# A change to a kernel

A Trainium2 kernel in raw Bass. Each change is traced through the code before it is run; then its result is given, and at the end why.

## The inputs

From the reference program:

~~~python
D_MODEL = 1024
BATCH = 1
SEQ = 512
DEPTH = 1
CHUNK = 64
PLE_DIM = 256
SB_HEADS = 8
SB_HEAD_DIM = 64
SB_WIDTH = SB_HEADS * SB_HEAD_DIM
SGU_GROUPS = 8
SGU_WIDTH = 512
SGU_GROUP_DIM = SGU_WIDTH // SGU_GROUPS
SGU_BLOCK = 128
QBLK = 128
N_EXPERTS = 32
TOP_K = 4
D_EXPERT = 1024
SWIGLU_ALPHA = 1.702
SWIGLU_LIMIT = 7.0
MOE_BLOCK = 128
EPS = 1e-6
SPLITS = (SB_WIDTH, SB_WIDTH, SB_WIDTH, SGU_WIDTH, SGU_WIDTH, D_MODEL, D_MODEL)
IN_COLS = sum(SPLITS)
kernel_name = 'hybrid_stickbreak_sgu_moe_block'
_drawn_inputs = setup_inputs
def setup_inputs(seed: int = 0) -> dict:
    key = jax.random.key(seed)
    ks = jax.random.split(key, 24)
    f32 = jnp.float32
    nrm = lambda k, shape, s: jax.random.normal(k, shape, f32) * s
    gain = lambda k, shape: 1.0 + 0.02 * jax.random.normal(k, shape, f32)
    return {
        'x': jax.random.normal(ks[0], (BATCH, SEQ, D_MODEL), f32),
        'p': jax.random.normal(ks[1], (DEPTH, BATCH, SEQ, PLE_DIM), f32),
        'g_mix': gain(ks[2], (DEPTH, D_MODEL)),
        'w_in': nrm(ks[3], (DEPTH, D_MODEL, IN_COLS), D_MODEL ** -0.5),
        'w_out_a': nrm(ks[4], (DEPTH, SB_WIDTH, D_MODEL), SB_WIDTH ** -0.5),
        'w_out_b': nrm(ks[5], (DEPTH, SGU_WIDTH, D_MODEL), SGU_WIDTH ** -0.5),
        'w_out': nrm(ks[6], (DEPTH, D_MODEL, D_MODEL), D_MODEL ** -0.5),
        'sgu_norm': gain(ks[7], (DEPTH, SGU_WIDTH)),
        'sgu_w': nrm(ks[8], (DEPTH, SGU_GROUPS, SGU_BLOCK, SGU_BLOCK), SGU_BLOCK ** -0.5),
        'sgu_b': 1.0 + 0.02 * jax.random.normal(ks[9], (DEPTH, SGU_GROUPS, SGU_BLOCK), f32),
        'g_moe': gain(ks[10], (DEPTH, D_MODEL)),
        'w_router': nrm(ks[11], (DEPTH, D_MODEL, N_EXPERTS), D_MODEL ** -0.5),
        'b_router': nrm(ks[12], (DEPTH, N_EXPERTS), 0.01),
        'w1': nrm(ks[13], (DEPTH, N_EXPERTS, D_MODEL, 2 * D_EXPERT), D_MODEL ** -0.5),
        'b1': nrm(ks[14], (DEPTH, N_EXPERTS, 2 * D_EXPERT), 0.02),
        'w2': nrm(ks[15], (DEPTH, N_EXPERTS, D_EXPERT, D_MODEL), D_EXPERT ** -0.5),
        'b2': nrm(ks[16], (DEPTH, N_EXPERTS, D_MODEL), 0.02),
        'g_ple': gain(ks[17], (DEPTH, D_MODEL)),
        'w_ple_gate': nrm(ks[18], (DEPTH, D_MODEL, D_MODEL), D_MODEL ** -0.5),
        'w_ple_proj': nrm(ks[19], (DEPTH, PLE_DIM, D_MODEL), PLE_DIM ** -0.5),
        'g_final': gain(ks[20], (D_MODEL,)),
    }
def setup_inputs(seed=0):
    import zlib
    import numpy as np
    out = dict(_drawn_inputs(seed))
    spreads = {}
    factors = {'b1': 6.145, 'b2': 7.048, 'g_ple': 45.33, 'g_final': 8.691}
    for name, (base, spread) in spreads.items():
        noise = np.random.default_rng([zlib.crc32(name.encode()), seed]).standard_normal(out[name].shape)
        drawn = base * np.exp(spread * noise) if base else spread * noise
        out[name] = jnp.asarray(drawn.astype(out[name].dtype))
    for name, factor in factors.items():
        out[name] = (out[name] * factor).astype(out[name].dtype)
    return out
~~~

## The kernel

This version passes the check below. Parts that the changes do not touch are left out, as marked.

~~~python
from contextlib import ExitStack
import concourse.bass as bass
from concourse import mybir
ALU = mybir.AluOpType
ACT = mybir.ActivationFunctionType
F32 = mybir.dt.float32
BF16 = mybir.dt.bfloat16
I32 = mybir.dt.int32
U32 = mybir.dt.uint32
AX_X = mybir.AxisListType.X
P = 128
EPS = 1e-6
SWIGLU_ALPHA = 1.702
SWIGLU_LIMIT = 7.0
TOP_K = 4
SLOTS = 64
SGU_CHUNK = 64
def hybrid_block(nc, x, p, g_mix, w_in, w_out_a, w_out_b, w_out, sgu_norm, sgu_w, sgu_b, g_moe, w_router,
                 b_router, w1, b1, w2, b2, g_ple, w_ple_gate, w_ple_proj, g_final, out, dbg=None):
    T, D = x.shape[1], x.shape[2]
    NT = T // P
    KD = D // P
    WIDTH = w_out_a.shape[1]
    KW = WIDTH // P
    HD = 64
    HP = WIDTH // (2 * HD)
    GROUPS = sgu_w.shape[1]
    E = w_router.shape[2]
    DE = w2.shape[2]
    PLE = p.shape[3]
    KP = PLE // P
    MAX_BLOCKS = (E * (SLOTS - 1) + T * TOP_K) // SLOTS
    NG = MAX_BLOCKS + 1
    ROWS = T + SLOTS
    CH = KD * WIDTH
    assert CH == 4096 and D == 1024 and DE == 1024 and NT == 4 and E == 32
    with ExitStack() as ctx:
        def sb(name, shape, dt=F32):
            return ctx.enter_context(nc.sbuf_tensor(name, shape, dt))
        def sem(name):
            return ctx.enter_context(nc.semaphore(name))
        c_rows = nc.dram_tensor("c_rows", (T, D), F32).ap()
        acc_rows = nc.dram_tensor("acc_rows", (ROWS, D), F32).ap()
        acc_halves = acc_rows.rearrange("r (h n) -> (r h) n", h=2)
        arena = sb("arena", [P, 11 * CH])
        def chunk(i, lo=0, n=CH):
            return arena[:, i * CH + lo:i * CH + lo + n]
        w1_buf = [[arena[:, (2 * e + b) * 2 * CH:(2 * e + b + 1) * 2 * CH].rearrange("p (k n) -> p k n", k=KD)
                   for b in range(2)] for e in range(2)]
        w2lo_buf = [chunk(8 + e).rearrange("p (k n) -> p k n", k=4) for e in range(2)]
        w2hi_buf = chunk(10).rearrange("p (k n) -> p k n", k=4)
        aT = chunk(0).rearrange("p (k t) -> p k t", k=KD)
        gateB = chunk(1).rearrange("p (k t) -> p k t", k=KD)
# ... lines 54 to 97 left out
        gate_tab = sb("gate_tab", [P, NG])
        cum_i = sb("cum_i", [P, E + 1], I32)
        g_idx = sb("g_idx", [SLOTS, 1], I32)
        s_idx = sb("s_idx", [P, 1], I32)
        g_moe_bc = xg
        ATT = (NT + 3 + 2 + 1) * P
# ... lines 104 to 119 left out
        cum_f = sb("cum_f", [P, E + 1])
        base64 = sb("base64", [P, E])
        zeros_e = sb("zeros_e", [P, E])
        posm = sb("posm", [P, NT, E])
        pos = sb("pos", [P, NT * TOP_K])
        pos_i = sb("pos_i", [P, 3, NT * TOP_K], I32)
        pos_f = sb("pos_f", [P, 2, NT * TOP_K])
        tab_t = xT[:, 0:2, :]
        ps = ctx.enter_context(nc.psum_tensor("ps", [P, 8, 512], F32))
        s = {n: sem(n) for n in (
            "x_in", "small_in", "g_bc_in", "wm_in", "bias_in", "x_again", "const_dve", "const_pool", "ident_ok",
            "sq_done", "rms_ok", "sqrt_done", "xn_ok", "xT_tr", "aT_act", "aT_dve", "wm_tr", "wmT_ok",
            "unit_done", "evac_act", "evac_dve", "z_done", "tri_done",
            "abs_ok", "ln_ok", "exp_ok", "sp_ok", "sp_masked", "w_ok", "w_masked",
            "ln_stats", "ln_std", "vs_ok", "ob_ok", "ob_tmp", "merged_ok", "oa_ok",
            "h_ok", "h_sq", "h_var", "h_std", "c_ok", "c_tr", "cT_ok", "logit_done", "c_written", "acc_done",
            "top_ok", "gexp_ok", "mask_ok", "rank_done", "route_ok", "table_done", "tables_ok",
            "dve_step", "act_step", "pool_step", "bias_ok",
            "w2hi_in", "tx_done", "xg_in", "xT_ok", "hA_done", "hB_done", "glu_ok", "sig_ok", "act_ok",
            "tA_done", "actT_ok", "mm2lo_done", "y_done", "y_ok", "y_free", "sel_ok", "moe_step", "tx_turn", "dma_turn",
            "ple_in", "acc_in", "p_tr", "pT_ok", "t_sq", "t_var", "t_std", "hn_ok", "hn_tr", "hnT_act", "hnT_dve",
            "pg_done", "pg_sig", "h2_ok", "f_sq", "f_var", "f_std", "out_ok", "out_written",
        )}
        w1_in = [[sem(f"w1_in_{e}{b}") for b in range(2)] for e in range(2)]
        w2lo_in = [sem(f"w2lo_in_{e}") for e in range(2)]
        ring_in = {c: sem(f"ring_in_{c}") for c in (2, 3, 6, 7)}
        GROUP_BUF = {"q": 2, "k": 3, "v": 6, "vs": 7, "u": 2, "ga0": 3, "ga1": 6, "gb0": 7, "gb1": 2,
                     "woa": 3, "wob": 2, "wo0": 7, "wo1": 6}
        LOAD_ORDER = ["q", "k", "v", "vs", "u", "ga0", "ga1", "gb0", "gb1", "woa", "wo1", "wo0", "wob"]
        COLS = {"q": 0, "k": 1, "v": 2, "u": 3, "vs": 4, "ga0": 5, "ga1": 6, "gb0": 7, "gb1": 8}
        fill = [(g, j) for g in ("vs", "u", "ga0", "ga1", "gb0", "gb1") for j in range(4)]
        units = [(g, j) for g in ("q", "k", "v") for j in range(4)]
        pe_plan = [("unit", u) for u in units]
        PER = len(fill) // HP // 2
        for hp in range(HP):
            pe_plan.append(("z", hp))
            pe_plan += [("unit", u) for u in fill[2 * PER * hp:2 * PER * hp + PER]]
            pe_plan.append(("tri", hp))
            pe_plan += [("unit", u) for u in fill[2 * PER * hp + PER:2 * PER * (hp + 1)]]
            pe_plan.append(("unit", ("out", hp)))
            if hp == 2:
                pe_plan += [("unit", ("sv", j)) for j in range(GROUPS // 2)]
            if hp == 0:
# ... lines 163 to 165 left out
        MIX_UNITS = len(units)
        units += [("wo", j) for j in range(2 * NT)]
        ON_ACT = ("q", "v", "vs", "u", "ga0", "ga1", "gb0", "gb1", "out")
        evac_of, counts = {}, {"evac_act": 0, "evac_dve": 0}
        for u in units:
            e = "evac_act" if u[0] in ON_ACT else "evac_dve"
            counts[e] += 1
            evac_of[u] = (e, counts[e])
        unit_no = {u: i + 1 for i, u in enumerate(units)}
        def unit_bank(u):
            return ps[:, 6 + (unit_no[u] - 1) % 2, :]
# ... lines 177 to 186 left out
        def ring_wait(eng, g):
            eng.wait_ge(ring_in[GROUP_BUF[g]], ring_count[g])
        OFF = {0: 0, 1: 512, 3: 896, 2: 1024}
        w_in_v = w_in[0].rearrange("(k p) n -> p k n", p=P)
        def ring_view(g, k=KD):
            return chunk(GROUP_BUF[g]).rearrange("p (k n) -> p k n", k=k)
        x_v = x[0].rearrange("(t p) d -> p t d", p=P)
        out_v = out[0].rearrange("(t p) d -> p t d", p=P)
        w1_v = w1[0].rearrange("e (k p) n -> p e k n", p=P)
        w2_v = w2[0].rearrange("e (k p) n -> p e k n", p=P)
        wg = w1_buf[0][0]
        wproj = chunk(2, 0, 2048).rearrange("p (k n) -> p k n", k=KP)
        p_sb = chunk(2, 2048, 1024).rearrange("p (t c) -> p t c", t=NT)
# ... lines 200 to 206 left out
        pp = chunk(3, 1024, 1024)
        acc_in = [sem(f"acc_in_{t}") for t in range(NT)]
        block = ctx.enter_context(nc.Block())
        @block.sync
        def _(sp):
            for t in range(NT):
                sp.dma_start(xs[:, t, :], x_v[:, t, :]).then_inc(s["x_in"], 16)
            with nc.allow_non_contiguous_dma(reason="gains by feature on partitions: 20 kB once"):
                sp.dma_start(g_mix_c[:], g_mix[0].rearrange("(k p) -> p k", p=P)).then_inc(s["small_in"], 16)
                sp.dma_start(sgu_g_c[:], sgu_norm[0].rearrange("(k p) -> p k", p=P)).then_inc(s["small_in"], 16)
# ... lines 217 to 223 left out
            def load_group(g):
                if prev_in_buf[g]:
                    sp.wait_ge(s["unit_done"], unit_no[last_unit[prev_in_buf[g]]])
                if g in COLS:
                    src = w_in_v[:, :, COLS[g] * WIDTH:(COLS[g] + 1) * WIDTH]
                elif g in ("woa", "wob"):
                    w = w_out_a if g == "woa" else w_out_b
                    src = w[0].rearrange("(k p) n -> p k n", p=P)
                else:
                    n = int(g[2])
                    src = w_out[0].rearrange("(k p) n -> p k n", p=P)[:, 4 * n:4 * n + 4, :]
                dst = ring_view(g, src.shape[1])
                sp.dma_start(dst, src).then_inc(ring_in[GROUP_BUF[g]], 16)
            for g in LOAD_ORDER[:4]:
                load_group(g)
            sp.dma_start(g_moe_bc[:], g_moe[0:1, :].to_broadcast([P, D])).then_inc(s["g_bc_in"], 16)
            for i in range(3):
                sp.dma_start(bias_f32[32 * i:32 * i + 32, 0:2 * DE], b1[0]).then_inc(s["bias_in"], 16)
                sp.dma_start(bias_f32[32 * i:32 * i + 32, 2 * DE:3 * DE], b2[0]).then_inc(s["bias_in"], 16)
            for g in LOAD_ORDER[4:-1]:
                load_group(g)
            sp.wait_ge(s["unit_done"], unit_no[("out", HP - 1)])
            for t in range(NT):
                sp.dma_start(xs[:, t, :], x_v[:, t, :]).then_inc(s["x_again"], 16)
            load_group(LOAD_ORDER[-1])
            def load_expert(e, par, w1a_free, w1b_free, w2lo_free, w2hi_free):
                w1a_free()
                sp.dma_start(w1_buf[par][0], w1_v[:, e, :, 0:DE]).then_inc(w1_in[par][0], 16)
                w1b_free()
                sp.dma_start(w1_buf[par][1], w1_v[:, e, :, DE:2 * DE]).then_inc(w1_in[par][1], 16)
                w2lo_free()
                sp.dma_start(w2lo_buf[par], w2_v[:, e, 0:4, :]).then_inc(w2lo_in[par], 16)
                w2hi_free()
                sp.dma_start(w2hi_buf, w2_v[:, e, 4:8, :]).then_inc(s["w2hi_in"], 16)
            load_expert(0, 0,
                        lambda: sp.wait_ge(s["merged_ok"], KD),
                        lambda: sp.wait_ge(s["unit_done"], unit_no[("wob", KD - 1)]),
                        lambda: sp.wait_ge(s["unit_done"], unit_no[("wob", KD - 1)]),
                        lambda: sp.wait_ge(s["ob_ok"], GROUPS // 2))
            def h_left():
                sp.wait_ge(s["unit_done"], len(units))
                sp.wait_ge(s["acc_done"], 16 * (NT + 1))
                sp.wait_ge(s["c_ok"], NT)
            cum1 = [None]
            def first_done():
                cum1[0] = sp.value_load(cum_i[0:1, 1:2], min_val=1, max_val=MAX_BLOCKS)
                sp.wait_ge(s["y_done"], cum1[0])
            load_expert(1, 1, h_left, lambda: None,
                        lambda: sp.wait_ge(s["tables_ok"], 1), first_done)
            with sp.Fori(1, E // 2) as i:
                for par in range(2):
                    two_back = sp.value_load(cum_i[0:1, bass.ds(2 * i + par - 1, 1)], min_val=1, max_val=MAX_BLOCKS)
                    one_back = sp.value_load(cum_i[0:1, bass.ds(2 * i + par, 1)], min_val=1, max_val=MAX_BLOCKS)
                    load_expert(2 * i + par, par,
                                lambda: sp.wait_ge(s["hA_done"], two_back),
                                lambda: sp.wait_ge(s["hB_done"], two_back),
                                lambda: sp.wait_ge(s["mm2lo_done"], two_back),
                                lambda: sp.wait_ge(s["y_done"], one_back))
            e30 = sp.value_load(cum_i[0:1, E - 1:E], min_val=1, max_val=MAX_BLOCKS)
            sp.wait_ge(s["hA_done"], e30)
            sp.dma_start(w1_buf[0][0], w_ple_gate[0].rearrange("(k p) n -> p k n", p=P)).then_inc(s["ple_in"], 16)
            sp.wait_ge(s["hB_done"], e30)
            sp.dma_start(wproj, w_ple_proj[0].rearrange("(k p) n -> p k n", p=P)).then_inc(s["ple_in"], 16)
            sp.dma_start(p_sb, p[0, 0].rearrange("(t p) d -> p t d", p=P)).then_inc(s["ple_in"], 16)
            sp.dma_start(gf_bc, g_final.rearrange("(a d) -> a d", a=1).to_broadcast([P, D])).then_inc(s["ple_in"], 16)
            nb = sp.value_load(cum_i[0:1, E:E + 1], min_val=1, max_val=MAX_BLOCKS)
            sp.wait_ge(s["acc_done"], 16 * (NT + 1) + nb * 16)
            for t in range(NT):
                sp.dma_start(hf[:, t, :], acc_rows[t * P:(t + 1) * P, :]).then_inc(acc_in[t], 16)
            for t in range(NT):
                sp.wait_ge(s["out_ok"], t + 1)
                sp.dma_start(out_v[:, t, :], outs_sb[:, t, :]).then_inc(s["out_written"], 16)
            sp.wait_ge(s["out_written"], 16 * NT)
        @block.tensor
        def _(pe):
            def wait_unit_bank(u):
                n = unit_no[u]
                if n > 2:
                    e, c = evac_of[units[n - 3]]
                    pe.wait_ge(s[e], c)
# ... lines 304 to 315 left out
            def product_T(u, w, j, rhs, nk):
                for k in range(nk):
                    last = pe.matmul(unit_bank(u), w[:, k, j * P:(j + 1) * P], rhs[:, k, :],
                                     start=(k == 0), stop=(k == nk - 1))
                return last
            def unit(u):
                g, j = u
                wait_unit_bank(u)
                if g in ("q", "k", "u", "ga0", "ga1", "gb0", "gb1"):
                    if j == 0:
                        ring_wait(pe, g)
                    last = product_T(u, ring_view(g), j, aT, KD)
                elif g in ("v", "vs"):
                    if j == 0:
                        ring_wait(pe, g)
                    w = ring_view(g)
                    for k in range(KD):
                        last = pe.matmul(unit_bank(u), aT[:, k, j * P:(j + 1) * P], w[:, k, :],
                                         start=(k == 0), stop=(k == KD - 1))
                elif g == "out":
                    pe.wait_ge(s["w_masked"], 2 * (j + 1))
                    for t in range(NT):
                        for i in range(2):
                            last = pe.matmul(unit_bank(u)[HD * i:HD * i + HD, t * P:],
                                             v[:, t, (2 * j + i) * HD:(2 * j + i + 1) * HD],
                                             att_e[i][:, OFF[t]:OFF[t] + (NT - t) * P],
                                             start=(t == 0), stop=(t == NT - 1), skip_group_check=True)
                elif g == "sv":
                    pe.wait_ge(s["vs_ok"], NT)
                    pe.wait_ge(s["wmT_ok"], 1)
                    for t in range(NT):
                        for i in range(2):
                            last = pe.matmul(unit_bank(u)[64 * i:64 * i + 64, t * P:(t + 1) * P],
                                             vs[:, t, (2 * j + i) * 64:(2 * j + i + 1) * 64],
                                             wmT[:, 2 * j + i, :], start=True, stop=True, skip_group_check=True)
                elif g == "woa":
                    if j == 0:
                        ring_wait(pe, g)
                        e, c = evac_of[("out", HP - 1)]
                        pe.wait_ge(s[e], c)
                    last = product_T(u, ring_view(g, KW), j, oaT, KW)
                elif g == "wob":
                    if j == 0:
                        ring_wait(pe, g)
                        pe.wait_ge(s["ob_ok"], GROUPS // 2)
                    last = product_T(u, ring_view(g, KW), j, obT, KW)
                else:
                    t, n = j // 2, j % 2
                    if j == 0:
# ... lines 365 to 372 left out
            for kind, a in pe_plan:
                if kind == "unit":
                    unit(a)
                elif kind == "z":
                    e, c = evac_of[("q", a)]
                    pe.wait_ge(s[e], c)
                    e, c = evac_of[("k", a)]
                    pe.wait_ge(s[e], c)
                    if a == 0:
                        pe.wait_ge(s["wmT_ok"], 1)
                    else:
                        pe.wait_ge(s["w_ok"], 2 * a)
                    for t in (0, 1, 3, 2):
                        for i in range(2):
                            z = ps[:, 3 * i:3 * i + 3, :].rearrange("p b n -> p (b n)")
                            last = pe.matmul(z[:, OFF[t]:OFF[t] + (NT - t) * P],
                                             kT[HD * i:HD * i + HD, a, t * P:(t + 1) * P],
                                             qT[HD * i:HD * i + HD, a, t * P:],
                                             start=(t != 3), stop=False, skip_group_check=True)
                    last.then_inc(s["z_done"], 1)
                elif kind == "tri":
                    for i in range(2):
                        pe.wait_ge(s["sp_masked"], 2 * a + i + 1)
                        z = ps[:, 3 * i:3 * i + 3, :].rearrange("p b n -> p (b n)")
                        sp_ = att_s[i]
                        for t in range(NT):
                            for t2 in range(t, NT):
                                n = (NT - t2) * P
                                end = OFF[t] + (NT - t) * P
                                last = pe.matmul(z[:, end - n:end], (tri if t2 == t else neg1)[:, :],
                                                 sp_[:, OFF[t2]:OFF[t2] + n], start=False, stop=(t2 == NT - 1),
                                                 skip_group_check=True)
                        last.then_inc(s["tri_done"], 1)
            def c_transposes(t):
                pe.wait_ge(s["c_ok"], t + 1)
                for k in range(KD):
                    last = pe.transpose(ps[:, k // 4, (k % 4) * P:(k % 4 + 1) * P], xs[:, t, k * P:(k + 1) * P],
                                        ident[:, :])
                last.then_inc(s["c_tr"], 1)
            def logits(t):
                pe.wait_ge(s["cT_ok"], t + 1)
                for k in range(KD):
                    last = pe.matmul(ps[:, 2, t * E:(t + 1) * E], cT[:, k, :], w_router_sb[:, k, :],
                                     start=(k == 0), stop=(k == KD - 1))
                last.then_inc(s["logit_done"], 1)
            def wo(t):
                unit(("wo", 2 * t))
                unit(("wo", 2 * t + 1))
# ... lines 421 to 432 left out
            for t in range(NT):
                for t2 in range(t + 1):
                    pe.matmul(ps[:, 3, t * E:(t + 1) * E], (upper_b if t2 == t else ones_b)[:, :], mask_b[:, t2, :],
                              start=(t2 == 0), stop=(t2 == t))
            for t in range(NT):
                last = pe.matmul(ps[:, 3, NT * E:(NT + 1) * E], ones_b[:, :], mask_b[:, t, :],
                                 start=(t == 0), stop=(t == NT - 1))
            last.then_inc(s["rank_done"], 1)
            pe.wait_ge(s["route_ok"], 1)
            for j in range(NT * TOP_K):
                last = pe.matmul(ps[:, 0, 0:2 * NG], route[:, j, 0:P], route[:, j, P:P + 2 * NG],
                                 start=(j == 0), stop=(j == NT * TOP_K - 1))
            last.then_inc(s["table_done"], 1)
            def x_transposes():
                for k in range(KD):
                    last = pe.transpose(ps[:, 3, k * SLOTS:(k + 1) * SLOTS], xg[0:SLOTS, k * P:(k + 1) * P],
                                        ident[0:SLOTS, 0:SLOTS])
                last.then_inc(s["tx_done"], 1)
            def act_transposes(b):
                for c in range(2):
                    last = pe.transpose(ps[:, 4 + b, c * P:(c + 1) * P], glu[:, b, c * P:(c + 1) * P], ident[:, :])
                last.then_inc(s["tA_done"], 1)
            pe.wait_ge(s["xg_in"], 16)
            x_transposes()
            def experts_block(g, e, par, i):
                pe.wait_ge(s["sel_ok"], e + 1)
                pe.wait_ge(s["xT_ok"], g + 1)
                for b in range(2):
                    pe.wait_ge(w1_in[par][b], 16 * (i + 1))
                    for half in range(2):
                        col = DE * b + 512 * half
                        pe.matmul(ps[64 * half:64 * half + 64, b, :], sel_cur[:, par, :], bias_sb[:, col:col + 512],
                                  start=True, stop=False, skip_group_check=True)
                    for k in range(KD):
                        for half in range(2):
                            last = pe.matmul(ps[64 * half:64 * half + 64, b, :], xT[:, k, :],
                                             w1_buf[par][b][:, k, 512 * half:512 * half + 512],
                                             start=False, stop=(k == KD - 1), skip_group_check=True)
                    last.then_inc(s["hA_done" if b == 0 else "hB_done"], 1)
                pe.wait_ge(s["xg_in"], 16 * g + 32)
                pe.sem_inc(s["tx_turn"], 1)
                x_transposes()
                for b in range(2):
                    pe.wait_ge(s["act_ok"], 2 * g + b + 1)
                    act_transposes(b)
                    pe.wait_ge(s["actT_ok"], 2 * g + b + 1)
                    if b == 0:
                        pe.wait_ge(w2lo_in[par], 16 * (i + 1))
                        pe.wait_ge(s["y_ok"], g + 1)
                        for half in range(2):
                            col = 2 * DE + 512 * half
                            pe.matmul(ps[64 * half:64 * half + 64, 2, :], sel_cur[:, par, :],
                                      bias_sb[:, col:col + 512], start=True, stop=False, skip_group_check=True)
                    else:
                        pe.wait_ge(s["w2hi_in"], 16 * (e + 1))
                    w2 = (w2lo_buf[par], w2hi_buf)[b]
                    for k in range(4):
                        for half in range(2):
                            last = pe.matmul(ps[64 * half:64 * half + 64, 2, :],
                                             actT[:, b, k % 2, 64 * (k // 2):64 * (k // 2) + 64],
                                             w2[:, k, 512 * half:512 * half + 512],
                                             start=False, stop=(b == 1 and k == 3), skip_group_check=True)
                    last.then_inc(s["mm2lo_done" if b == 0 else "y_done"], 1)
            with pe.Fori(0, E // 2) as i:
                for par in range(2):
                    e = 2 * i + par
                    first = pe.value_load(cum_i[0:1, bass.ds(e, 1)], min_val=0, max_val=MAX_BLOCKS)
                    end = pe.value_load(cum_i[0:1, bass.ds(e + 1, 1)], min_val=1, max_val=MAX_BLOCKS)
                    with pe.Fori(first, end) as g:
                        experts_block(g, e, par, i)
            pe.wait_ge(s["ple_in"], 64)
            for k in range(KP):
                for t in range(NT):
                    last = pe.transpose(ps[:, 6 + k, t * P:(t + 1) * P], p_sb[:, t, k * P:(k + 1) * P], ident[:, :])
            last.then_inc(s["p_tr"], 1)
            pe.wait_ge(s["pT_ok"], 1)
            def hn_transposes(t):
                pe.wait_ge(s["hn_ok"], t + 1)
                if t:
                    pe.wait_ge(s["hnT_act"], t)
                    pe.wait_ge(s["hnT_dve"], t)
                for k in range(KD):
                    last = pe.transpose(ps[:, k // 4, (k % 4) * P:(k % 4 + 1) * P], hn[t % 2][:, k * P:(k + 1) * P],
                                        ident[:, :])
                last.then_inc(s["hn_tr"], 1)
            def gate(t):
                if t:
                    pe.wait_ge(s["h2_ok"], t)
# ... lines 521 to 537 left out
        def _(act):
# ... lines 539 to 549 left out
            def evac(u):
# ... lines 551 to 553 left out
                if g == "q":
                    ins = act.activation(qT[:, j, :], bank, ACT.Copy, scale=float(HD) ** -0.5)
                elif g == "v":
                    ins = act.activation(v[:, j, :], bank, ACT.Copy)
                elif g == "out":
                    ins = act.activation(oaT[:, j, :], bank, ACT.Copy)
                elif g == "vs":
                    ins = act.activation(vs[:, j, :], bank, ACT.Gelu_apprx_tanh)
                elif g == "u":
                    ins = act.activation(uT[:, j, :], bank, ACT.Gelu_apprx_tanh)
                else:
                    if g == "gb0" and j == 0:
                        act.wait_ge(s["bias_ok"], 1)
                    dst = gateA if g[1] == "a" else gateB
                    ins = act.activation(dst[:, 4 * int(g[2]) + j, :], bank, ACT.Exp, scale=-1.0)
                ins.then_inc(s["evac_act"], 1)
            for kind, a in pe_plan:
                if kind == "unit" and a[0] in ON_ACT:
                    evac(a)
                elif kind == "z":
                    for i in range(2):
                        z = ps[:, 3 * i:3 * i + 3, :].rearrange("p b n -> p (b n)")
# ... lines 576 to 583 left out
                        act.activation(att_e[i], att_e[i], ACT.Ln, bias=1.0).then_inc(s["ln_ok"], 1)
                elif kind == "tri":
                    for i in range(2):
                        z = ps[:, 3 * i:3 * i + 3, :].rearrange("p b n -> p (b n)")
# ... lines 588 to 592 left out
            def square_h(t):
                act.wait_ge(s["h_ok"], 2 * (t + 1))
                act.activation(ps[:, 4:6, :].rearrange("p b n -> p (b n)"), h[:, t, :], ACT.Square,
                               accum_out=small[:, 20 + t:21 + t]).then_inc(s["h_sq"], 1)
                act.wait_ge(s["h_var"], t + 1)
                act.activation(small[:, 28 + t:29 + t], small[:, 24 + t:25 + t], ACT.Sqrt).then_inc(s["h_std"], 1)
            def cT_copy(t):
                act.wait_ge(s["c_tr"], t + 1)
                act.activation(cT[:, :, :].rearrange("p k t -> p (k t)"), ps[:, 0:2, :].rearrange("p b n -> p (b n)"),
                               ACT.Copy).then_inc(s["cT_ok"], 1)
# ... lines 603 to 615 left out
            def x_copy():
                act.activation(xT[:, :, :].rearrange("p k s -> p (k s)"), ps[:, 3, :], ACT.Copy).then_inc(s["xT_ok"], 1)
            act.wait_ge(s["tx_done"], 1)
            x_copy()
            n_all = act.value_load(cum_i[0:1, E:E + 1], min_val=1, max_val=MAX_BLOCKS)
            with act.Fori(0, n_all) as g:
                for b in range(2):
                    act.wait_ge(s["glu_ok"], 2 * g + b + 1)
                    act.activation(sig[:, b, :], glu[:, b, :], ACT.Sigmoid, scale=SWIGLU_ALPHA).then_inc(s["sig_ok"], 1)
                act.wait_ge(s["tx_done"], g + 2)
                x_copy()
                for b in range(2):
# ... lines 628 to 633 left out
            def square_f(t):
                act.wait_ge(acc_in[t], 16)
                act.activation(ps[:, 4:6, :].rearrange("p b n -> p (b n)"), hf[:, t, :], ACT.Square,
                               accum_out=small[:, 32 + t:33 + t]).then_inc(s["t_sq"], 1)
                act.wait_ge(s["t_var"], t + 1)
                act.activation(small[:, 40 + t:41 + t], small[:, 36 + t:37 + t], ACT.Sqrt).then_inc(s["t_std"], 1)
            def hnT_copy(t):
                act.wait_ge(s["hn_tr"], t + 1)
                for k in range(KD // 2):
                    last = act.activation(hnT[t % 2][:, k, :], ps[:, k // 4, (k % 4) * P:(k % 4 + 1) * P], ACT.Copy,
                                          scale=g_ple_c[:, k:k + 1])
                last.then_inc(s["hnT_act"], 1)
# ... lines 646 to 662 left out
        def _(dve):
            done = [0]
            def link(ins):
                done[0] += 1
                ins.then_inc(s["dve_step"], 1)
                dve.wait_ge(s["dve_step"], done[0])
# ... lines 669 to 678 left out
            for k in range(1, KD, 2):
                dve.tensor_scalar(aT[:, k, :], ps[:, k, :], g_mix_c[:, k:k + 1], None, ALU.mult).then_inc(s["aT_dve"], 1)
            dve.wait_ge(s["wm_tr"], 1)
            link(dve.tensor_copy(wmT[:, :, :].rearrange("p g t -> p (g t)"),
# ... lines 683 to 707 left out
            def sigmoid(u):
                g, j = u
                e, c = evac_of[u]
                dve.wait_ge(s[e], c)
                gt = (gateA if g[1] == "a" else gateB)[:, 4 * int(g[2]) + j, :]
                link(dve.tensor_scalar(gt, gt, 1.0, None, ALU.add))
                link(dve.reciprocal(gt, gt))
            for kind, a in pe_plan:
# ... lines 716 to 719 left out
                elif kind == "unit" and a == ("vs", 3):
                    dve.wait_ge(s["evac_act"], evac_of[a][1])
                    for t in range(NT):
                        link(dve.bn_stats(bn6[:, t, :], vs[:, t, :]))
                        link(dve.bn_aggr(bn2[:, t, :], bn6[:, t, :]))
                    dve.tensor_scalar(small[:, 8:12], bn2[:, :, 1], EPS, None, ALU.add).then_inc(s["ln_stats"], 1)
                elif kind == "ln":
                    dve.wait_ge(s["ln_std"], 1)
# ... lines 728 to 755 left out
            for t in range(NT):
                link(dve.tensor_tensor(lg[:, t, :], ps[:, 2, t * E:(t + 1) * E], b_router_bc[:, :], ALU.add))
                link(dve.max(top_v[:, t, :], lg[:, t, :]))
                link(dve.max_index(top_i[:, t, :], top_v[:, t, :], lg[:, t, :]))
            dve.tensor_scalar(nmax[:, :], top_v[:, :, 0], -1.0, None, ALU.mult).then_inc(s["top_ok"], 1)
            link(dve.tensor_copy(top_f[:, :, :], top_i[:, :, :]))
            dve.wait_ge(s["const_pool"], 1)
# ... lines 763 to 817 left out
            STEPS = 10
            def experts_block(g):
                for b in range(2):
                    hh = ps[:, b, :].rearrange("p (n two) -> p n two", two=2)
                    dve.wait_ge(s["hA_done" if b == 0 else "hB_done"], g + 1)
                    dve.tensor_scalar(glu[:, b, :], hh[:, :, 0], SWIGLU_LIMIT, None, ALU.min).then_inc(s["glu_ok"], 1)
                    dve.tensor_scalar(lin[:, b, :], hh[:, :, 1], SWIGLU_LIMIT, -SWIGLU_LIMIT, ALU.min,
                                      ALU.max).then_inc(s["moe_step"], 1)
                    dve.wait_ge(s["sig_ok"], 2 * g + b + 1)
                    dve.tensor_tensor(glu[:, b, :], glu[:, b, :], sig[:, b, :], ALU.mult).then_inc(s["moe_step"], 1)
                    dve.wait_ge(s["moe_step"], 4 * g + 2 * b + 2)
                    dve.scalar_tensor_tensor(out=glu[:, b, :], in0=lin[:, b, :], scalar=1.0, in1=glu[:, b, :],
                                             op0=ALU.add, op1=ALU.mult).then_inc(s["act_ok"], 1)
                dve.wait_ge(s["y_done"], g + 1)
                dve.wait_ge(s["acc_done"], 16 * g + 16 * (NT + 1))
                dve.tensor_scalar(y_sb[:, :], ps[:, 2, :], gate_tab[:, bass.ds(g, 1)], None,
                                  ALU.mult).then_inc(s["y_ok"], 1)
# ... lines 835 to 844 left out
            def norm_f(t):
                dve.wait_ge(s["t_sq"], t + 1)
                dve.tensor_scalar(small[:, 36 + t:37 + t], small[:, 32 + t:33 + t], 1.0 / D, EPS, ALU.mult,
                                  ALU.add).then_inc(s["t_var"], 1)
                dve.wait_ge(s["t_std"], t + 1)
                link(dve.reciprocal(small[:, 62:63], small[:, 40 + t:41 + t]))
                dve.tensor_scalar(hn[t % 2], hf[:, t, :], small[:, 62:63], None, ALU.mult).then_inc(s["hn_ok"], 1)
            def hnT_copy(t):
                dve.wait_ge(s["hn_tr"], t + 1)
                for k in range(KD // 2, KD):
                    last = dve.tensor_scalar(hnT[t % 2][:, k, :], ps[:, k // 4, (k % 4) * P:(k % 4 + 1) * P],
                                             g_ple_c[:, k:k + 1], None, ALU.mult)
                last.then_inc(s["hnT_dve"], 1)
# ... lines 858 to 877 left out
        def _(pool):
            done = [0]
            def link(ins):
                done[0] += 1
                ins.then_inc(s["pool_step"], 1)
                pool.wait_ge(s["pool_step"], done[0])
            link(pool.memset(ident[:], 0.0))
            pool.affine_select(out=ident[:], in_=ident[:], pattern=[[-1, P]], compare_op=ALU.not_equal, fill=1.0,
                               base=0, channel_multiplier=1).then_inc(s["ident_ok"], 1)
            pool.memset(neg1[:], -1.0)
            pool.memset(tri[:], -1.0)
# ... lines 889 to 891 left out
            link(pool.affine_select(out=tri[:], in_=tri[:], pattern=[[-1, P]], compare_op=ALU.is_ge, fill=0.0,
                                    base=0, channel_multiplier=1))
            link(pool.affine_select(out=upper_b[:], in_=upper_b[:], pattern=[[1, P]], compare_op=ALU.is_gt, fill=0.0,
                                    base=0, channel_multiplier=-1))
            for j in range(3):
                v_ = sel_sb[32 * j:32 * j + 32, :]
                link(pool.affine_select(out=v_, in_=v_, pattern=[[-1, E + 1]], compare_op=ALU.not_equal, fill=1.0,
                                        base=0, channel_multiplier=1))
            link(pool.iota(iota_i[:], pattern=[[1, NG]], base=0, channel_multiplier=0))
            link(pool.iota(pad_i[:, 0:NT], pattern=[[P, NT]], base=1, channel_multiplier=1))
            for half in range(2):
                sl = slice(64 * half, 64 * half + 64)
                link(pool.iota(pad_i[sl, 4:5], pattern=[[1, 1]], base=2 * T + 2, channel_multiplier=2))
                link(pool.iota(pad_i[sl, 5:6], pattern=[[1, 1]], base=half - 2, channel_multiplier=0))
            pool.tensor_copy(tok1_f[:, :], pad_i[:, 0:NT])
            link(pool.tensor_copy(pad_c[:, :], pad_i[:, 4:6]))
# ... lines 908 to 910 left out
            for j in (1, 2):
                for r in range(j, 3):
                    rows = slice(32 * r, 32 * r + 32)
                    link(pool.tensor_tensor(bias_f32[rows, :], bias_f32[rows, :], bias_sb[rows, :], ALU.subtract))
                    link(pool.tensor_copy(bias_sb[rows, :], bias_f32[rows, :]))
            pool.sem_inc(s["bias_ok"], 1)
            pool.dma_start(acc_rows[T:ROWS, :], x[0, 0:SLOTS, :]).then_inc(s["acc_done"], 16)
            def mask_diagonals(a):
                for t in range(NT):
                    d = a[:, OFF[t]:OFF[t] + P]
                    last = pool.affine_select(out=d, in_=d, pattern=[[1, P]], compare_op=ALU.is_gt, fill=0.0,
                                              base=0, channel_multiplier=-1)
                return last
            for hp in range(HP):
                for i in range(2):
                    pool.wait_ge(s["sp_ok"], 2 * hp + i + 1)
                    mask_diagonals(att_s[i]).then_inc(s["sp_masked"], 1)
                for i in range(2):
                    pool.wait_ge(s["w_ok"], 2 * hp + i + 1)
                    mask_diagonals(att_e[i]).then_inc(s["w_masked"], 1)
            for t in range(NT):
                pool.wait_ge(s["h_ok"], 2 * (t + 1))
                pool.dma_start(acc_rows[t * P:(t + 1) * P, :], h[:, t, :]).then_inc(s["acc_done"], 16)
                pool.wait_ge(s["c_ok"], t + 1)
                pool.dma_start(c_rows[t * P:(t + 1) * P, :], xs[:, t, :]).then_inc(s["c_written"], 16)
            def gather():
                pool.indirect_dma_start(out=xg[0:SLOTS, :], out_offset=None, in_=c_rows,
                                        in_offset=bass.IndirectOffsetOnAxis(ap=g_idx[:, 0:1], axis=0),
                                        ).then_inc(s["xg_in"], 16)
            pool.wait_ge(s["tables_ok"], 1)
            link(pool.tensor_copy(g_idx[:, :], tok_idx[0:SLOTS, 0:1]))
            pool.wait_ge(s["c_written"], 16 * NT)
            gather()
            base = done[0]
            n_all = pool.value_load(cum_i[0:1, E:E + 1], min_val=1, max_val=MAX_BLOCKS)
            with pool.Fori(0, n_all) as g:
                pool.wait_ge(s["tx_done"], g + 1)
                pool.tensor_copy(g_idx[:, :], tok_idx[0:SLOTS, bass.ds(g + 1, 1)]).then_inc(s["pool_step"], 1)
                pool.wait_ge(s["pool_step"], 2 * g + base + 1)
                pool.sem_inc(s["dma_turn"], 1)
                gather()
                pool.wait_ge(s["acc_done"], 16 * g + 16 * (NT + 1))
                pool.tensor_copy(s_idx[:, :], dst_idx[:, bass.ds(g, 1)]).then_inc(s["pool_step"], 1)
                pool.wait_ge(s["pool_step"], 2 * g + base + 2)
                pool.wait_ge(s["y_ok"], g + 2)
                pool.sem_inc(s["dma_turn"], 1)
                pool.indirect_dma_start(out=acc_halves, out_offset=bass.IndirectOffsetOnAxis(ap=s_idx[:, 0:1], axis=0),
                                        in_=y_sb[:, :], in_offset=None, compute_op=ALU.add).then_inc(s["acc_done"], 16)
_INS = ["x", "p", "g_mix", "w_in", "w_out_a", "w_out_b", "w_out", "sgu_norm", "sgu_w", "sgu_b", "g_moe", "w_router",
        "b_router", "w1", "b1", "w2", "b2", "g_ple", "w_ple_gate", "w_ple_proj", "g_final"]
def kernel(**inputs):
    import numpy as _np
    import concourse.bacc as _bacc
    from concourse import mybir as _mybir
    from concourse.bass_utils import run_bass_kernel_spmd as _run
    nc = _bacc.Bacc("TRN2", target_bir_lowering=False, num_devices=1)
    arrays, args = {}, []
    for name in _INS:
        a = _np.ascontiguousarray(inputs[name])
        arrays[f"in_{name}_dram"] = a
        args.append(nc.dram_tensor(f"in_{name}_dram", a.shape, _mybir.dt.from_np(a.dtype), kind="ExternalInput").ap())
    shape = inputs["x"].shape
    args.append(nc.dram_tensor("out_0_dram", shape, _mybir.dt.float32, kind="ExternalOutput").ap())
    hybrid_block(nc, *args)
    r = _run(nc, [arrays], core_ids=[0])
    return r.results[0]["out_0_dram"]
~~~

## The check

Each version is built for the chip and then run in the instruction-level simulator with its race detector on. The run must end, and the outputs must be finite and agree with the reference within bounds. A version can fail by a data race, a semaphore race, a deadlock, NaN or inf, wrong values, a read of memory that it has not written, or a refusal by the build. The simulator fills memory that was never written with NaN and refuses most reads of bytes that still belong to an earlier tile.

## Change 1, to the kernel above

~~~diff
--- before.py
+++ after.py
@@ -135,13 +135,13 @@
             "h_ok", "h_sq", "h_var", "h_std", "c_ok", "c_tr", "cT_ok", "logit_done", "c_written", "acc_done",
             "top_ok", "gexp_ok", "mask_ok", "rank_done", "route_ok", "table_done", "tables_ok",
             "dve_step", "act_step", "pool_step", "bias_ok",
-            "w2hi_in", "tx_done", "xg_in", "xT_ok", "hA_done", "hB_done", "glu_ok", "sig_ok", "act_ok",
+            "tx_done", "xg_in", "xT_ok", "hA_done", "hB_done", "glu_ok", "sig_ok", "act_ok",
             "tA_done", "actT_ok", "mm2lo_done", "y_done", "y_ok", "y_free", "sel_ok", "moe_step", "tx_turn", "dma_turn",
             "ple_in", "acc_in", "p_tr", "pT_ok", "t_sq", "t_var", "t_std", "hn_ok", "hn_tr", "hnT_act", "hnT_dve",
             "pg_done", "pg_sig", "h2_ok", "f_sq", "f_var", "f_std", "out_ok", "out_written",
         )}
-        w1_in = [[sem(f"w1_in_{e}{b}") for b in range(2)] for e in range(2)]
-        w2lo_in = [sem(f"w2lo_in_{e}") for e in range(2)]
+        PIECES = 12
+        piece_in = [sem(f"piece_in_{j}") for j in range(4)]
         ring_in = {c: sem(f"ring_in_{c}") for c in (2, 3, 6, 7)}
         GROUP_BUF = {"q": 2, "k": 3, "v": 6, "vs": 7, "u": 2, "ga0": 3, "ga1": 6, "gb0": 7, "gb1": 2,
                      "woa": 3, "wob": 2, "wo0": 7, "wo1": 6}
@@ -246,16 +246,24 @@
             for t in range(NT):
                 sp.dma_start(xs[:, t, :], x_v[:, t, :]).then_inc(s["x_again"], 16)
             load_group(LOAD_ORDER[-1])
-            def load_expert(e, par, w1a_free, w1b_free, w2lo_free, w2hi_free):
-                w1a_free()
-                sp.dma_start(w1_buf[par][0], w1_v[:, e, :, 0:DE]).then_inc(w1_in[par][0], 16)
-                w1b_free()
-                sp.dma_start(w1_buf[par][1], w1_v[:, e, :, DE:2 * DE]).then_inc(w1_in[par][1], 16)
-                w2lo_free()
-                sp.dma_start(w2lo_buf[par], w2_v[:, e, 0:4, :]).then_inc(w2lo_in[par], 16)
-                w2hi_free()
-                sp.dma_start(w2hi_buf, w2_v[:, e, 4:8, :]).then_inc(s["w2hi_in"], 16)
-            load_expert(0, 0,
+            def load_expert(e, par, first, w1a_free, w1b_free, w2lo_free, w2hi_free):
+                free = {0: w1a_free, 4: w1b_free, 8: w2lo_free, 10: w2hi_free}
+                for j in range(PIECES):
+                    if j in free:
+                        free[j]()
+                    if j >= 3:
+                        sp.wait_ge(piece_in[(j - 3) % 4], 16 * (3 * e + (j - 3) // 4 + 1))
+                    elif not first:
+                        sp.wait_ge(piece_in[(j + 1) % 4], 16 * (3 * e))
+                    if j < 8:
+                        k = slice(2 * (j % 4), 2 * (j % 4) + 2)
+                        dst, src = w1_buf[par][j // 4][:, k, :], w1_v[:, e, k, DE * (j // 4):DE * (j // 4 + 1)]
+                    else:
+                        k = 2 * (j % 2)
+                        dst = (w2lo_buf[par] if j < 10 else w2hi_buf)[:, k:k + 2, :]
+                        src = w2_v[:, e, 2 * (j - 8):2 * (j - 8) + 2, :]
+                    sp.dma_start(dst, src).then_inc(piece_in[j % 4], 16)
+            load_expert(0, 0, True,
                         lambda: sp.wait_ge(s["merged_ok"], KD),
                         lambda: sp.wait_ge(s["unit_done"], unit_no[("wob", KD - 1)]),
                         lambda: sp.wait_ge(s["unit_done"], unit_no[("wob", KD - 1)]),
@@ -268,13 +276,13 @@
             def first_done():
                 cum1[0] = sp.value_load(cum_i[0:1, 1:2], min_val=1, max_val=MAX_BLOCKS)
                 sp.wait_ge(s["y_done"], cum1[0])
-            load_expert(1, 1, h_left, lambda: None,
+            load_expert(1, 1, False, h_left, lambda: None,
                         lambda: sp.wait_ge(s["tables_ok"], 1), first_done)
             with sp.Fori(1, E // 2) as i:
                 for par in range(2):
                     two_back = sp.value_load(cum_i[0:1, bass.ds(2 * i + par - 1, 1)], min_val=1, max_val=MAX_BLOCKS)
                     one_back = sp.value_load(cum_i[0:1, bass.ds(2 * i + par, 1)], min_val=1, max_val=MAX_BLOCKS)
-                    load_expert(2 * i + par, par,
+                    load_expert(2 * i + par, par, False,
                                 lambda: sp.wait_ge(s["hA_done"], two_back),
                                 lambda: sp.wait_ge(s["hB_done"], two_back),
                                 lambda: sp.wait_ge(s["mm2lo_done"], two_back),
@@ -454,16 +462,17 @@
                 last.then_inc(s["tA_done"], 1)
             pe.wait_ge(s["xg_in"], 16)
             x_transposes()
-            def experts_block(g, e, par, i):
+            def experts_block(g, e, par):
                 pe.wait_ge(s["sel_ok"], e + 1)
                 pe.wait_ge(s["xT_ok"], g + 1)
                 for b in range(2):
-                    pe.wait_ge(w1_in[par][b], 16 * (i + 1))
                     for half in range(2):
                         col = DE * b + 512 * half
                         pe.matmul(ps[64 * half:64 * half + 64, b, :], sel_cur[:, par, :], bias_sb[:, col:col + 512],
                                   start=True, stop=False, skip_group_check=True)
                     for k in range(KD):
+                        if k % 2 == 0:
+                            pe.wait_ge(piece_in[k // 2], 16 * (3 * e + b + 1))
                         for half in range(2):
                             last = pe.matmul(ps[64 * half:64 * half + 64, b, :], xT[:, k, :],
                                              w1_buf[par][b][:, k, 512 * half:512 * half + 512],
@@ -477,16 +486,15 @@
                     act_transposes(b)
                     pe.wait_ge(s["actT_ok"], 2 * g + b + 1)
                     if b == 0:
-                        pe.wait_ge(w2lo_in[par], 16 * (i + 1))
                         pe.wait_ge(s["y_ok"], g + 1)
                         for half in range(2):
                             col = 2 * DE + 512 * half
                             pe.matmul(ps[64 * half:64 * half + 64, 2, :], sel_cur[:, par, :],
                                       bias_sb[:, col:col + 512], start=True, stop=False, skip_group_check=True)
-                    else:
-                        pe.wait_ge(s["w2hi_in"], 16 * (e + 1))
                     w2 = (w2lo_buf[par], w2hi_buf)[b]
                     for k in range(4):
+                        if k % 2 == 0:
+                            pe.wait_ge(piece_in[2 * b + k // 2], 16 * (3 * e + 3))
                         for half in range(2):
                             last = pe.matmul(ps[64 * half:64 * half + 64, 2, :],
                                              actT[:, b, k % 2, 64 * (k // 2):64 * (k // 2) + 64],
@@ -499,7 +507,7 @@
                     first = pe.value_load(cum_i[0:1, bass.ds(e, 1)], min_val=0, max_val=MAX_BLOCKS)
                     end = pe.value_load(cum_i[0:1, bass.ds(e + 1, 1)], min_val=1, max_val=MAX_BLOCKS)
                     with pe.Fori(first, end) as g:
-                        experts_block(g, e, par, i)
+                        experts_block(g, e, par)
             pe.wait_ge(s["ple_in"], 64)
             for k in range(KP):
                 for t in range(NT):
@@ -942,20 +950,26 @@
             pool.wait_ge(s["c_written"], 16 * NT)
             gather()
             base = done[0]
-            n_all = pool.value_load(cum_i[0:1, E:E + 1], min_val=1, max_val=MAX_BLOCKS)
-            with pool.Fori(0, n_all) as g:
+            def gather_next(g):
                 pool.wait_ge(s["tx_done"], g + 1)
                 pool.tensor_copy(g_idx[:, :], tok_idx[0:SLOTS, bass.ds(g + 1, 1)]).then_inc(s["pool_step"], 1)
                 pool.wait_ge(s["pool_step"], 2 * g + base + 1)
                 pool.sem_inc(s["dma_turn"], 1)
                 gather()
+            def scatter(g, n):
                 pool.wait_ge(s["acc_done"], 16 * g + 16 * (NT + 1))
                 pool.tensor_copy(s_idx[:, :], dst_idx[:, bass.ds(g, 1)]).then_inc(s["pool_step"], 1)
-                pool.wait_ge(s["pool_step"], 2 * g + base + 2)
+                pool.wait_ge(s["pool_step"], base + n)
                 pool.wait_ge(s["y_ok"], g + 2)
                 pool.sem_inc(s["dma_turn"], 1)
                 pool.indirect_dma_start(out=acc_halves, out_offset=bass.IndirectOffsetOnAxis(ap=s_idx[:, 0:1], axis=0),
                                         in_=y_sb[:, :], in_offset=None, compute_op=ALU.add).then_inc(s["acc_done"], 16)
+            gather_next(0)
+            n_all = pool.value_load(cum_i[0:1, E:E + 1], min_val=E, max_val=MAX_BLOCKS)
+            with pool.Fori(1, n_all) as g:
+                gather_next(g)
+                scatter(g - 1, 2 * g + 2)
+            scatter(n_all - 1, 2 * n_all)
 _INS = ["x", "p", "g_mix", "w_in", "w_out_a", "w_out_b", "w_out", "sgu_norm", "sgu_w", "sgu_b", "g_moe", "w_router",
         "b_router", "w1", "b1", "w2", "b2", "g_ple", "w_ple_gate", "w_ple_proj", "g_final"]
 def kernel(**inputs):
~~~

### Trace

1. The hunks in order.
- Semaphores: `w2hi_in`, `w1_in`, `w2lo_in` go; `piece_in[0..3]` and `PIECES = 12` come.
- `load_expert`: four DMAs become twelve of two k-rows each into `w1_buf[par]`, `w2lo_buf[par]`, `w2hi_buf`; piece j increments `piece_in[j % 4]`; new waits on SP.
- The three call sites gain `first`.
- TensorE first matmuls (banks 0, 1): wait on `piece_in[k // 2]`.
- TensorE second matmuls (bank 2): wait on `piece_in[2 * b + k // 2]`.
- The call drops `i`.
- Pool: `gather_next(g)` now precedes `scatter(g - 1)`; touches `g_idx`, `s_idx`, `xg`, `y_sb`, `pool_step`, `dma_turn`, `acc_done`, `xg_in`; `min_val=E`.

2. Shapes. j=0..3 write `w1_buf[par][0][:, 0:2..6:8, :]` from columns 0:1024, j=4..7 write buffer 1 from 1024:2048. j=8, 9 write `w2lo` rows 0:2, 2:4 from w2 rows 0:2, 2:4; j=10, 11 write `w2hi` rows 0:2, 2:4 from rows 4:6, 6:8. Each is [128, 2, 1024] fp32 on both sides, and all bytes are covered. The four free-waits stand before the first piece of each buffer.

3. Counts. Each semaphore gets three pieces per expert, so piece j of expert e brings `piece_in[j % 4]` to 16·(3e + j//4 + 1). Can two DMAs be in flight on one semaphore? The Trainium skill, DMA: Bandwidth & Descriptors, warns that a shared semaphore can then reach a count before the earlier DMA has landed. Before piece j ≥ 3 SP waits for piece j−3: e=0, j=3 waits `piece_in[0] >= 16`; j=11 waits `piece_in[0] >= 48`. For e=1, j=0,1,2 wait on semaphores 1,2,3 at 48, which are pieces 9,10,11 of expert 0. For e=31, j=11 waits `piece_in[0] >= 16·96 = 1536`. Piece j−4, the predecessor on the same semaphore, was waited for before piece j−1 was issued; for j=0 that is piece 8, waited at j=11. One DMA per semaphore is in flight at a time.

4. TensorE waits. `piece_in[k // 2] >= 16 * (3e + b + 1)` is piece 4b + k//2, rows k, k+1 of `w1_buf[par][b]`. `piece_in[2b + k // 2] >= 16 * (3e + 3)` is piece 8 + 2b + k//2: b=0 gives 8, 9; b=1 gives 10, 11. For e=5, b=1, k=2: `piece_in[3] >= 288`, the third piece on that semaphore for expert 5. Later increments may raise the value further, but each is issued only after SP has seen the earlier full count, so the waited value always means the right piece has landed.

5. Can SP and TensorE block each other? Piece 10 of expert e waits `y_done >= one_back`, the end of expert e−1, whose pieces are all issued earlier. Pieces 0..9 wait for expert e−2 only. TensorE on expert e needs only pieces of e. No cycle. The later `ple_in` load into `w1_buf[0][0]` follows `hA_done >= e30`, which follows the waits on expert 30's pieces.

6. `pool_step` counts, with increments after `base` numbered. `gather_next(0)` is 1 and waits base+1. g=1: `gather_next(1)` is 2 and waits `2 * g + base + 1` = base+3. This increment comes from the copy in `scatter(0, 4)`, which Pool issues only after that wait in its own instruction stream.

7. Is there another increment that closes the gap? In the old loop each trip made two increments in the order gather, scatter: gather of trip g was number 2g+1, scatter 2g+2, so both constants held. In the new order the sequence is G0=1, G1=2, S0=3, G2=4, S1=5; gather g ≥ 1 is number 2g and scatter g−1 is number 2g+1. The waits ask 2g+1 and 2g+2, each one more than exists. `base = done[0]` is taken after the `link` of the first `g_idx` copy, unchanged, and the passing code fixes its meaning: the old wait base+1 on trip 0 was met by exactly one copy, and `link` counts every earlier increment. The diff adds no increment between `gather_next(0)` and the loop: only the `value_load`. `pool_step` is incremented in the printed code only by Pool's `link` and these two copies; had another engine added to it, the old waits would have been off. `dma_turn` is a different semaphore.

8. The last call as a cross-check. n_all gathers (g=0..n_all−1) and n_all scatters give 2·n_all increments; `scatter(n_all - 1, 2 * n_all)` waits base + 2·n_all, which fits the numbering of step 7: the last loop trip g=n_all−1 ends at 2g+1 = 2·n_all − 1. In that trip the loop's scatter would already ask 2g+2 = 2·n_all, a value reached only by the final call. So the tail constant agrees with the true count and the two in-loop constants do not.

9. Is trip g=1 reached? The loop runs when n_all ≥ 2. 512 tokens × 4 picks over 64-slot blocks need at least 32 blocks. Pool's earlier wait in that trip is `tx_done >= 2`: the first `x_transposes` gives 1; block 0 gives 2 after `xg_in >= 32`, which `gather_next(0)` supplies, and after expert 0's pieces 0..7. So Pool arrives, copies `g_idx` (value base+2), and waits on base+3 for ever.

10. What the others do then. `scatter(0)` is never issued, so `acc_done` stays at 16·5 = 80. TensorE finishes block 0, VectorE writes `y_sb` for g=0 (`acc_done >= 80` is met). In block 1 TensorE stops at `xg_in >= 16·1 + 32 = 48`, the value being 32. SP stops at a `y_done` or `hA_done` wait for later experts. All engines come to rest.

11. Is a race met before that? The copy into `g_idx` at g=1 follows `tx_done >= 2`, which follows `xg_in >= 32`, the completion of the gather that read `g_idx`. The gather of `gather_next(0)` into `xg` follows `tx_done >= 1`, the transposes that read it. The `tx_done >= 2` increment follows TensorE's wait on `xg_in` and is unchanged. The weight pieces are ordered by steps 3 and 4. The waits of `load_expert(1)` on `piece_in` come between `h_left` and `tables_ok` and only add order.

12. The build. The new SP waits use register expressions in e such as `16 * (3 * e + ...)`, of the same form as the removed `16 * (e + 1)`; `bass.ds(g - 1, 1)` has g ≥ 1, and `n_all - 1` lies in 31..62, inside NG = 64. How many registers the twelve waits per expert cost, the Trainium skill does not say; the printed lines show no refusal. `min_val=E` holds at 32 blocks or more.

13. Weighing. The weight pipeline closes: the riskiest access, TensorE reading a piece, is ordered by the per-piece wait and SP's wait three pieces back. The Pool wait on `pool_step >= 2 * g + base + 1` at g=1 asks for an increment that only a later instruction of the same engine makes, on every schedule. The run is expected to stop there as a deadlock; a refusal over registers is a lesser possibility.

Verdict before the run: it deadlocks (chance of passing: 3 in 100).

### Result

The version deadlocked.

~~~text
DeadlockException: Deadlock detected!
simulate(): machine quiescent with 8 timeline(s) still parked — deadlock:
  Core 0: PL waits for an instruction of its own.
  The program has branches, so an instruction said to be still to come may never run.
  Core 0: PL is stuck at I-2958 (EventSemaphore, just before kernel.py:945): pool_step (Sem156) is 24 and must be >= 25. PL I-2948 (TensorCopy, kernel.py:955) adds 1 on each pass of its loop, and PL is stuck in that loop at I-2958; 2 more instructions would add to it.
  Core 0: DVE is stuck at I-3094 (FusedRegOps, just before kernel.py:841): y_done (Sem169) is 1 and must be >= 2. PE I-1475 (Matmult, kernel.py:499) adds 1 on each pass of its loop, and PE is stuck in that loop at I-1426; 1 more instruction would add to it.
  Core 0: PE is stuck at I-1426 (EventSemaphore, just before kernel.py:456): xg_in (Sem159) is 32 and must be >= 48. PL I-2961 (DMACopy, kernel.py:945) would add 16, but comes 2 instructions after I-2958, where PL is stuck.
  Core 0: ACT is stuck at I-1978 (Activation, kernel.py:625): tx_done (Sem158) is 2 and must be >= 3. PE I-1434 (Matmult, kernel.py:456) adds 1 on each pass of its loop, and PE is stuck in that loop at I-1426; 1 more instruction would add to it.
  Core 0: SP is stuck at I-163 (EventSemaphore, just before kernel.py:265): y_done (Sem169) is 1 and must be >= 2. PE I-1475 (Matmult, kernel.py:499) adds 1 on each pass of its loop, and P
~~~

## Trying a fix

Steps 6, 7 and 9 found this: `pool_step` is 24, `base` plus 2, while the first looped `gather_next` asks 25, 2*1 + `base` + 1. A repair that keeps the new order and these `pool_step` waits must ask 2g in looped gathers, 1 in gather 0, and 2g + 1 in looped scatters, where 2g + 2 repeats the slip.

~~~diff
--- before.py
+++ after.py
@@ -951,8 +951,8 @@
             gather()
             base = done[0]
-            def gather_next(g):
+            def gather_next(g, n):
                 pool.wait_ge(s["tx_done"], g + 1)
                 pool.tensor_copy(g_idx[:, :], tok_idx[0:SLOTS, bass.ds(g + 1, 1)]).then_inc(s["pool_step"], 1)
-                pool.wait_ge(s["pool_step"], 2 * g + base + 1)
+                pool.wait_ge(s["pool_step"], base + n)
                 pool.sem_inc(s["dma_turn"], 1)
                 gather()
@@ -965,9 +965,9 @@
                 pool.indirect_dma_start(out=acc_halves, out_offset=bass.IndirectOffsetOnAxis(ap=s_idx[:, 0:1], axis=0),
                                         in_=y_sb[:, :], in_offset=None, compute_op=ALU.add).then_inc(s["acc_done"], 16)
-            gather_next(0)
+            gather_next(0, 1)
             n_all = pool.value_load(cum_i[0:1, E:E + 1], min_val=E, max_val=MAX_BLOCKS)
             with pool.Fori(1, n_all) as g:
-                gather_next(g)
-                scatter(g - 1, 2 * g + 2)
+                gather_next(g, 2 * g)
+                scatter(g - 1, 2 * g + 1)
             scatter(n_all - 1, 2 * n_all)
 _INS = ["x", "p", "g_mix", "w_in", "w_out_a", "w_out_b", "w_out", "sgu_norm", "sgu_w", "sgu_b", "g_moe", "w_router",
~~~

Each Pool wait now asks exactly for the copy just issued: 1, then 2g and 2g + 1 in trip g, then 2 * n_all after the loop, so index copies finish before their DMAs start. `acc_done` and `tx_done` still guard reuse of `s_idx` and `g_idx`. The remaining risk is a fault past block 1 that the deadlock hid, in the piece waits over later experts or in a left-out user of `dma_turn`; the printed orderings make it small. Chance of passing: 90 in 100.

The patched version passed the check.

The run confirms that the piece loads and the reordered gather and scatter end with right outputs in the simulator; the patched version was not run on a chip. It cures the fault: each new constant equals the number of the copy just before its wait, so no order is added and no part of the change given up. The two corrected constants were run together, so neither is proven alone. The printed lines show no further place to mend.

## Why change 1 failed

A wait cannot be met by an increment that its own engine issues only after it. The rule comes from the code and the message. Before the change the order within a trip was gather, then scatter, so gather g was increment 2g+1 and scatter g was 2g+2, and each of the same constants was met by the copy issued just before its wait.

A chip would hang too (not run): the Trainium skill, Debugging Trainium Hangs, lists unsatisfiable semaphore waits as a cause.

The trace in hindsight. Steps 6 and 7 decided it. The scatter constant `2 * g + 2` was a second real slip, hidden behind the first; the patched version has `2 * g + 1`.

Step 5, "Pieces 0..9 wait for expert e−2 only": pieces 0..2 also wait for pieces 9..11 of expert e−1; no cycle follows. Step 11, the `piece_in` waits "come between `h_left` and `tables_ok`": eight do, the four at j=8..11 follow `tables_ok`.

Step 7 inferred the absence of other `pool_step` increments in left-out lines, and the pass of the patched version bears that out. Steps 9 and 10 took block 0's progress through left-out lines, and the message confirms it. The register doubt of step 12 is settled: the kernel built.

To carry over. When a trip is peeled off or two steps of a loop body swap places on one engine, number that engine's own step-semaphore increments in the new issue order and recompute every wait on it for the first loop trip and the tail, including constants the diff leaves untouched.
